# A change to a kernel

A Trainium2 kernel in raw Bass. Each change is traced through the code before it is run; then its result is given, and at the end why.

## The inputs

From the reference program:

~~~python
D_MODEL = 2048
BATCH = 1
SEQ = 256
DEPTH = 1
HEAD_DIM = 128
ROPE_THETA = 10000.0
NORM_EPS = 1e-6
Q_BLOCK = 128
NEG_INF = -1e30
TINY = 1e-30
NSA_HEADS = 8
NSA_KV_GROUPS = 2
NSA_HPG = NSA_HEADS // NSA_KV_GROUPS
CMP_BLOCK = 32
CMP_STRIDE = 16
CMP_HIDDEN = 256
SEL_BLOCK = 64
SEL_TOPK = 16
SEL_Q_CHUNK = 32
FORCED_SCORE = 1e4
WINDOW = 512
FOX_HEADS = 8
PEER_HEADS = 8
PEER_N_KEYS = 128
PEER_N_EXPERTS = PEER_N_KEYS * PEER_N_KEYS
PEER_KEY_DIM = 256
PEER_HALF = PEER_KEY_DIM // 2
PEER_TOPK = 16
PEER_TOKEN_CHUNK = 128
NSA_Q_W = NSA_HEADS * HEAD_DIM
NSA_KV_W = NSA_KV_GROUPS * HEAD_DIM
NSA_GATE_W = 3 * NSA_HEADS
FOX_W = FOX_HEADS * HEAD_DIM
IN_WIDTHS = (NSA_Q_W, NSA_KV_W, NSA_KV_W, NSA_KV_W, NSA_KV_W, NSA_KV_W, NSA_KV_W, NSA_GATE_W, FOX_W, FOX_W, FOX_W, FOX_HEADS, D_MODEL, D_MODEL)
IN_TOTAL = sum(IN_WIDTHS)
kernel_name = 'nsa_fox_peer_hybrid_block'
_drawn_inputs = setup_inputs
def setup_inputs(seed: int = 0) -> dict:
    key = jax.random.key(seed)
    ks = jax.random.split(key, 24)
    f32 = jnp.float32
    def nrm(k, shape, scale):
        return jax.random.normal(k, shape, f32) * scale
    return {
        'x': nrm(ks[0], (BATCH, SEQ, D_MODEL), 1.0),
        'norm_mix_gain': 1.0 + nrm(ks[1], (DEPTH, D_MODEL), 0.05),
        'w_in': nrm(ks[2], (DEPTH, D_MODEL, IN_TOTAL), D_MODEL ** -0.5),
        'nsa_gate_bias': nrm(ks[3], (DEPTH, NSA_GATE_W), 0.1),
        'fox_forget_bias': 3.0 + nrm(ks[4], (DEPTH, FOX_HEADS), 0.5),
        'merge_gate_bias': nrm(ks[5], (DEPTH, 2 * D_MODEL), 0.1),
        'k_cmp_pos': nrm(ks[6], (DEPTH, CMP_BLOCK, HEAD_DIM), 0.1),
        'k_cmp_w1': nrm(ks[7], (DEPTH, CMP_BLOCK * HEAD_DIM, CMP_HIDDEN), (CMP_BLOCK * HEAD_DIM) ** -0.5),
        'k_cmp_w2': nrm(ks[8], (DEPTH, CMP_HIDDEN, HEAD_DIM), CMP_HIDDEN ** -0.5),
        'v_cmp_pos': nrm(ks[9], (DEPTH, CMP_BLOCK, HEAD_DIM), 0.1),
        'v_cmp_w1': nrm(ks[10], (DEPTH, CMP_BLOCK * HEAD_DIM, CMP_HIDDEN), (CMP_BLOCK * HEAD_DIM) ** -0.5),
        'v_cmp_w2': nrm(ks[11], (DEPTH, CMP_HIDDEN, HEAD_DIM), CMP_HIDDEN ** -0.5),
        'w_up_nsa': nrm(ks[12], (DEPTH, NSA_Q_W, D_MODEL), NSA_Q_W ** -0.5),
        'w_up_fox': nrm(ks[13], (DEPTH, FOX_W, D_MODEL), FOX_W ** -0.5),
        'w_out': nrm(ks[14], (DEPTH, D_MODEL, D_MODEL), D_MODEL ** -0.5),
        'norm_ffn_gain': 1.0 + nrm(ks[15], (DEPTH, D_MODEL), 0.05),
        'peer_w_query': nrm(ks[16], (DEPTH, D_MODEL, PEER_HEADS * PEER_KEY_DIM), D_MODEL ** -0.5),
        'peer_sub_keys_1': nrm(ks[17], (DEPTH, PEER_HEADS, PEER_N_KEYS, PEER_HALF), PEER_HALF ** -0.5),
        'peer_sub_keys_2': nrm(ks[18], (DEPTH, PEER_HEADS, PEER_N_KEYS, PEER_HALF), PEER_HALF ** -0.5),
        'peer_expert_down': nrm(ks[19], (DEPTH, PEER_N_EXPERTS, D_MODEL), D_MODEL ** -0.5),
        'peer_expert_up': nrm(ks[20], (DEPTH, PEER_N_EXPERTS, D_MODEL), 0.5),
        'norm_final_gain': 1.0 + nrm(ks[21], (D_MODEL,), 0.05),
    }
def setup_inputs(seed=0):
    import zlib
    import numpy as np
    out = dict(_drawn_inputs(seed))
    spreads = {}
    factors = {'nsa_gate_bias': 2.92, 'k_cmp_pos': 4.273}
    for name, (base, spread) in spreads.items():
        noise = np.random.default_rng([zlib.crc32(name.encode()), seed]).standard_normal(out[name].shape)
        drawn = base * np.exp(spread * noise) if base else spread * noise
        out[name] = jnp.asarray(drawn.astype(out[name].dtype))
    for name, factor in factors.items():
        out[name] = (out[name] * factor).astype(out[name].dtype)
    return out
~~~

## The kernel

This version passes the check below. Parts that the changes do not touch are left out, as marked.

~~~python
from contextlib import ExitStack
import numpy as np
import concourse.bass as bass
from concourse import mybir
F32 = mybir.dt.float32
F32R = mybir.dt.float32r
U32 = mybir.dt.uint32
ALU = mybir.AluOpType
ACT = mybir.ActivationFunctionType
AX_X = mybir.AxisListType.X
P = 128
SEQ = 256
D = 2048
HALVES = SEQ // P
HD = 128
ROT = HD // 2
KC = D // P
NSA_H, GROUPS, HPG = 8, 2, 4
FOX_H = 8
CMP_STRIDE, CMP_BLOCK, CMP_HID = 16, 32, 256
NCMP = SEQ // CMP_STRIDE - CMP_BLOCK // CMP_STRIDE + 1
SCALE = float(HD) ** -0.5
# ... lines 23 to 25 left out
GELU_C0, GELU_C1 = 0.7978845608028654, 0.044715
PEER_H, NKEYS, TOPK = 8, 128, 16
SLOTS = PEER_H * TOPK
LOWEST = -3.0e38
# ... lines 30 to 32 left out
CT = {}
def _columns():
    at = 0
# ... lines 36 to 42 left out
def const_table():
    t = np.zeros((P, NCONST + NKEYS), np.float32)
    t[:, NCONST:] = np.arange(NKEYS)
    def put(name, a):
        lo, hi = CT[name]
# ... lines 48 to 57 left out
    end = np.arange(NCMP) * CMP_STRIDE + CMP_BLOCK - 1
# ... lines 59 to 71 left out
KPP = 4
GATES0, UPS0, OUT0, QRY0, NBLK = 11, 19, 23, 27, 31
# ... lines 74 to 76 left out
UNITS = [("fox", h) for h in range(FOX_H)] + [(b, h) for h in range(NSA_H) for b in ("sel", "win")]
NU = len(UNITS)
NSETUP, NLATE = 6, 6
# ... lines 80 to 88 stand in the diff
          k_cmp_w2, v_cmp_pos, v_cmp_w1, v_cmp_w2, w_up_nsa, w_up_fox, w_out, norm_ffn_gain, peer_w_query,
          peer_sub_keys_1, peer_sub_keys_2, peer_expert_down, peer_expert_up, norm_final_gain, consts, out):
    with ExitStack() as ctx:
        def sem(name):
            return ctx.enter_context(nc.semaphore(name))
        base = -(-nc.sbuf_base // 512) * 512
        def at(name, shape, kb, dt=F32):
            n = int(np.prod(shape[1:])) * 4
            assert base + kb * 1024 + n <= nc.sbuf_usable_end, name
            return nc.alloc_sbuf_tensor_at(name, shape, dt, offset=int(base + kb * 1024))
        ct = at("ct", [P, NCONST], 0)
        cols = at("cols", [P, P], 4.5)
        rows = at("rows", [64, 2, P], 5)
# ... lines 102 to 104 left out
        cut = [0]
# ... lines 106 to 114 left out
        def const(name, parts=P):
            lo, hi = CT[name]
            return ct[0:parts, lo:hi]
        ident = const("ident")
# ... lines 119 to 130 left out
        final_row = at("final_row", [P, D], 10)
# ... lines 132 to 136 left out
        xres = at("xres", [P, HALVES, D], 138)
# ... lines 138 to 143 left out
        xn = at("xn", [P, HALVES, D], 162)
# ... lines 145 to 156 left out
        down_rows = [at(f"down_rows{r}", [P, D], 42 + 8 * r if r < 4 else 8 * r - 22) for r in range(RING)]
# ... lines 158 to 161 left out
        val = at("val", [P, HALVES, PEER_H, 2, TOPK], 160)
        ind = at("ind", [P, HALVES, PEER_H, 2, TOPK], 198, U32)
        top = at("top", [P, HALVES, PEER_H, TOPK], 200)
        pos = at("pos", [P, HALVES, PEER_H, TOPK], 201, U32)
        gw = at("gw", [P, HALVES, PEER_H, TOPK], 202)
        eidx = at("eidx", [P, HALVES, SLOTS], 203, U32)
# ... lines 168 to 186 stand in the diff
        ss4 = tile(HALVES, 4)
        wsum = tile(2, PEER_H)
        rms = tile(3 * HALVES)
        rstd = tile(3 * HALVES)
        eps = tile(1)
# ... lines 192 to 217 left out
        psum = ctx.enter_context(nc.psum_tensor("psum", [P, 8, 512], F32))
# ... lines 219 to 227 left out
        act_seq = sem("act_seq")
# ... lines 229 to 236 left out
        squares = sem("squares")
# ... lines 238 to 275 left out
        lo_done = sem("lo_done")
        piece_used = sem("piece_used")
# ... lines 278 to 295 left out
        keyT_done = sem("keyT_done")
        ks_ps = sem("ks_ps")
        topk_read = sem("topk_read")
# ... lines 299 to 311 stand in the diff
        inner_done = sem("inner_done")
        tanh_done = sem("tanh_done")
        w_done = sem("w_done")
        w_ps = sem("w_ps")
        wT_done = sem("wT_done")
        dist_done = sem("dist_done")
        oh2_ready = sem("oh2_ready")
# ... lines 319 to 325 stand in the diff
        c_lo_done = sem("c_lo_done")
        half_summed = sem("half_summed")
        chunk_used = sem("chunk_used")
        row_loaded = sem("row_loaded")
        x2_done = sem("x2_done")
        y_done = sem("y_done")
# ... lines 332 to 340 left out
        def f32(a):
            return a.bitcast(F32)
# ... lines 343 to 347 left out
        SCORE_BANKS = ((2, 3, 6, 7), (4, 5, 6, 7))
# ... lines 349 to 354 left out
        def v_of(kind, h, kb):
            if kind == "fox":
                return vf[:, kb, h * HD:(h + 1) * HD]
            return kvsw[:, kb, ("sel", "win").index(kind), GROUPS + h // HPG, :]
        def head_slot(kind, h):
            return h if kind == "fox" else FOX_H + h
        def o_place(hs):
# ... lines 362 to 367 stand in the diff
            sp.dma_start(x_in[:, 0, :], x_v[:, 0, :]).then_inc(x_loaded[0], 16)
            sp.dma_start(x_in[:, 1, :], x_v[:, 1, :]).then_inc(x_loaded[1], 16)
            for dst, src in ((rows[0:32, 0, :], merge_gate_bias[0].rearrange("(c p) -> c p", p=P)),
                             (rows[32:48, 0, :], norm_mix_gain[0].rearrange("(c p) -> c p", p=P)),
                             (rows[48:64, 0, :], norm_ffn_gain[0].rearrange("(c p) -> c p", p=P)),
                             (rows[0:32, 1, :], k_cmp_pos[0]), (rows[32:64, 1, :], v_cmp_pos[0])):
                sp.dma_start(dst, src).then_inc(setup_loaded, 16)
            def load(b, src, first=False):
                for p in range(PIECES):
                    if not first:
                        sp.wait_ge(lo_done, 4 * (b - 1) + p + 1)
                    sp.dma_start(raw[:, p], src(p)).then_inc(raw_loaded[p], 16)
            def w_in_piece(col):
                return lambda p: w_in_v[:, KPP * p:KPP * p + KPP, col]
            for b in range(GATES0):
                col = W_IN_COL[b]
                if b == CMP_AFTER + 1:
                    for kv, w1 in enumerate((k_cmp_w1, v_cmp_w1)):
                        w1_v = w1[0].rearrange("(r d) h -> d r h", d=HD)
                        for p in range(PIECES):
                            if kv == 0:
                                sp.wait_ge(lo_done, 4 * (b - 1) + p + 1)
                            else:
                                sp.wait_ge(cmp_used, p + 1)
                            sp.dma_start(raw[:, p].rearrange("p k n -> p (k n)").rearrange("p (r h) -> p r h", h=CMP_HID),
                                         w1_v[:, 8 * p:8 * p + 8, :]).then_inc(raw_loaded[p], 16)
                    for p in range(PIECES):
                        sp.wait_ge(cmp_used, PIECES + p + 1)
                        sp.dma_start(raw[:, p], w_in_piece(slice(col, col + 512))(p)).then_inc(raw_loaded[p], 16)
# ... lines 397 to 400 left out
            for c in range(4):
                cs = slice(512 * c, 512 * c + 512)
                load(UPS0 + c, lambda p: (w_un_v if p < 2 else w_uf_v)[:, KPP * (p % 2):KPP * (p % 2) + KPP, cs])
            sp.wait_ge(o_hi_done, 16)
            sp.dma_start(xres[:], x_v).then_inc(xres_loaded, 16)
            for c in range(4):
                cs = slice(512 * c, 512 * c + 512)
                load(OUT0 + c, lambda p: w_out_v[:, KPP * p:KPP * p + KPP, cs])
            for c in range(4):
                cs = slice(512 * c, 512 * c + 512)
# ... lines 411 to 423 stand in the diff
                    sp.wait_ge(y_done, 2 * half + q + 1)
                    sp.dma_start(out_v[:, half, cs], xn[:, half, cs]).then_inc(stored, 16)
            sp.wait_ge(stored, 2 * 16 * HALVES)
        @block.tensor
        def _(pe):
            def mm(*a, **k):
                return nc.tensor.matmul(*a, skip_group_check=True, **k)
            pe.wait_ge(setup_loaded, 16 * NSETUP)
            nc.tensor.transpose(psum[:, 7, 0:64], rows[:, 0, :], ident[0:64, 0:64])
            nc.tensor.transpose(psum[:, 7, 64:128], rows[:, 1, :], ident[0:64, 0:64]).then_inc(cols_ps, 1)
# ... lines 434 to 443 left out
            def nat_piece(hi, lo, p, banks, n=512, kpp=KPP, w0=0):
                for k in range(kpp):
                    kk = kpp * p + k
                    for half in range(HALVES):
# ... lines 448 to 451 left out
                        last = mm(o, act_lo[:, kk, t], hi[:, k, :], start=False, stop=kk == KC - 1)
                return last
            def tr_piece(hi, lo, ahi, alo, k0, bank, nk):
                for k in range(KPP):
                    kk = k0 + k
                    for c in range(4):
                        o = psum[:, bank + c // 2, (c % 2) * SEQ:(c % 2 + 1) * SEQ]
                        cs = slice(c * P, (c + 1) * P)
                        first = kk == 0 and c % 2 == 0
# ... lines 461 to 684 left out
            def key_scores(half, pair):
                for j in range(4 * pair, 4 * pair + 4):
                    last = mm(psum[:, SCORE_BANKS[half][pair], (j % 4) * NKEYS:(j % 4 + 1) * NKEYS],
                              qT[:, j, half * P:(half + 1) * P], keysT[:, j, :], start=True, stop=True)
                return last
            def scores_behind(c):
                def behind(p):
                    if p == 0:
                        pe.wait_ge(actA, QRY0 + c - 8)
                        pe.wait_ge(dveA, QRY0 + c - 8)
                        key_scores(0, c - 1).then_inc(ks_ps, 1)
# ... lines 696 to 702 left out
            pe.wait_ge(actA, NBLK - 8)
            pe.wait_ge(dveA, NBLK - 8)
            key_scores(0, 3).then_inc(ks_ps, 1)
            pe.wait_ge(topk_read, 4)
            for pair in range(4):
                last = key_scores(1, pair)
            last.then_inc(ks_ps, 1)
            def numbers_T(half):
                pe.wait_ge(num_done, half + 1)
                if half > 0:
                    pe.wait_ge(numT_done, half)
                for l in range(2):
                    ins = nc.tensor.transpose(psum[:, 0, l * P:(l + 1) * P], key12[:, l, :], ident)
                ins.then_inc(num_ps, 1)
            def weights_T(half):
# ... lines 718 to 736 stand in the diff
                for q in range(2):
                    spread(i * 2 + q, 0, q)
            weights_T(1)
            with pe.Fori(NB // 2, NB) as i:
                for q in range(2):
# ... lines 742 to 766 stand in the diff
            def seq(ins):
                ins.then_inc(pool_seq, 1)
                n[0] += 1
            def rope(x1, x2, cos, sin, t1, t2, done, count):
                tt = nc.gpsimd.tensor_tensor
                seq(tt(t1, x1, sin, ALU.mult))
# ... lines 773 to 779 left out
                tt(x2, x2, t1, ALU.add).then_inc(done, 1)
                pool.wait_ge(done, count)
            def table(name, heads):
# ... lines 783 to 794 left out
            def ctable(name):
                return const(name, NCMP).unsqueeze(1).to_broadcast([NCMP, GROUPS, ROT])
            pool.wait_ge(kc_done, 1)
            rope(kc[:, :, 0:ROT], kc[:, :, ROT:HD], ctable("cosc"), ctable("sinc"), crt[:, 0], crt[:, 1], kcr_done, 1)
            pool.wait_ge(abT_done, 1)
            pool.wait_ge(cmp_used, 8)
# ... lines 801 to 833 stand in the diff
            n = [0]
            def seq(ins):
                ins.then_inc(act_seq, 1)
                n[0] += 1
# ... lines 838 to 840 left out
            def norm_stats(src, junk, i, half):
                seq(A(junk[:, half, :], src[:, half, :], ACT.Square, accum_out=ss[:, i:i + 1]))
                act.wait_ge(act_seq, n[0])
                A(rms[:, i:i + 1], ss[:, i:i + 1], ACT.Sqrt, bias=eps[:, 0:1], scale=1.0 / D).then_inc(squares, 1)
            def split_x(n0, gain, q):
                for k in range(4 * q, 4 * q + 4):
                    act.wait_ge(xT_ps, n0 + k + 1)
                    A(act_hi[:, k, :], psum[:, X_BANKS[n0 > 0][k % 4], 0:SEQ], ACT.Copy,
                      scale=cols[:, gain + k:gain + k + 1]).then_inc(act_hi_done, 1)
# ... lines 850 to 853 left out
            def ld(dst, src):
                act.dma_start(dst, src).then_inc(late_loaded, 16)
# ... lines 856 to 1022 left out
            def part_squares(c):
                act.wait_ge(dveA, OUT0 + c - 7)
                for half in range(HALVES):
                    ins = A(xn[:, half, 512 * c:512 * c + 512], xres[:, half, 512 * c:512 * c + 512], ACT.Square,
                            accum_out=ss4[:, half, c:c + 1])
# ... lines 1028 to 1033 left out
            for f in range(4):
                act.wait_ge(keyT_ps, f + 1)
                nc.scalar.copy(keysT[:, 4 * f:4 * f + 4, :].rearrange("p j k -> p (j k)"), psum[:, 6 + f % 2, :]).then_inc(keyT_done, 1)
            part_squares(3)
            act.wait_ge(ms_done, 1)
            A(rms[:, HALVES:2 * HALVES], ss[:, HALVES:2 * HALVES], ACT.Sqrt, bias=eps[:, 0:1],
              scale=1.0 / D).then_inc(squares, 1)
# ... lines 1041 to 1054 left out
                hi_piece(b, 3)
            evac(NBLK - 1)
            def soft_exp_of(i, half, h0, h1):
# ... lines 1058 to 1065 stand in the diff
                    soft_exp_of(k + 1, half, h, h + 2)
            def numbers_out(half):
                act.wait_ge(num_ps, half + 1)
# ... lines 1069 to 1089 stand in the diff
                nc.scalar.copy(W[:, 1 - half, :, bass.ds(t0, BT)].rearrange("p i t -> p t i"),
                               psum[:, 2 + par, :].rearrange("p (t i) -> p t i", i=NKEYS)).then_inc(W_out, 1)
            soft_pairs(range(0, 4))
            numbers_out(0)
            soft_pairs(range(4, 6))
            gelu_tanh_of(0)
            weights_out(0)
            soft_pairs(range(6, 8))
            numbers_out(1)
            for q in range(2):
                one_hots(q, 0, q, BT * q, first=True)
            with act.Fori(0, NB // 2 - 1) as i:
                for q in range(2):
                    spread_out(i * 2 + q, 0, q, i * (2 * BT) + BT * q)
# ... lines 1104 to 1120 stand in the diff
                one_hots(NB + q, 1, q, BT * q)
            with act.Fori(NB // 2, NB - 1) as i:
                for q in range(2):
                    spread_out(i * 2 + q, 1, q, i * (2 * BT) + (BT * q - P))
                    one_hots(i * 2 + (q + 2), 1, q, i * (2 * BT) + (BT * (q + 2) - P))
# ... lines 1126 to 1138 stand in the diff
        @block.vector
        def _(dve):
            V = nc.vector
            tt, ts, stt = V.tensor_tensor, V.tensor_scalar, V.scalar_tensor_tensor
            n = [0]
            def seq(ins):
                ins.then_inc(dve_seq, 1)
                n[0] += 1
            def settle():
                dve.wait_ge(dve_seq, n[0])
# ... lines 1149 to 1151 left out
            V.memset(eps, EPS).then_inc(const_done, 1)
            def inverse_rms(i0, count):
                dve.wait_ge(squares, count)
                seq(V.reciprocal(rstd[:, i0:i0 + HALVES], rms[:, i0:i0 + HALVES]))
                settle()
            def scale_rows(dst, src, i0, q):
                cs = slice(512 * q, 512 * q + 512)
# ... lines 1159 to 1161 left out
            def lo_x(n0, gain, q):
                for k in range(4 * q, 4 * q + 4):
                    dve.wait_ge(act_hi_done, n0 + k + 1)
                    stt(act_lo[:, k, :], psum[:, X_BANKS[n0 > 0][k % 4], 0:SEQ], cols[:, gain + k:gain + k + 1],
                        f32(act_hi[:, k, :]), ALU.mult, ALU.subtract).then_inc(act_lo_done, 1)
# ... lines 1167 to 1414 left out
            def topk_end(half, h0, h1):
# ... lines 1416 to 1430 left out
                oh = onehot[:, hs].rearrange("p h s c -> p (h s) c")
# ... lines 1432 to 1442 left out
                V.tensor_copy(eidx[:, half, ks], eidf[:, ks]).then_inc(eidx_done, 1)
                if h1 == PEER_H:
                    V.sem_inc(num_done, 1)
            def topk_weights(count, half, h0, h1):
                hs = slice(h0, h1)
# ... lines 1448 to 1458 left out
            V.tensor_reduce(ss[:, HALVES:2 * HALVES], ss4[:], AX_X, ALU.add).then_inc(ms_done, 1)
# ... lines 1460 to 1463 left out
            scale_rows(xn, xres, HALVES, 2)
            lo_piece(QRY0, 1)
            lo_x(KC, FFN_G, 1)
            scale_rows(xn, xres, HALVES, 3)
            def with_gain(half):
# ... lines 1469 to 1479 stand in the diff
            lo_piece(QRY0, 3)
            with_gain(0)
            for c in (1, 2):
# ... lines 1483 to 1494 left out
                dve.wait_ge(ks_ps, c)
                top_lists(0, 2 * c - 2)
                lo_piece(b, 3)
                top_lists(0, 2 * c - 1)
# ... lines 1499 to 1563 stand in the diff
                else:
                    k, part = ((G - 2) // 3 + 2, (G - 2) % 3) if G < 8 else ((G - 8) // 3 + 4, (G - 8) % 3)
                half, h = k // 4, 2 * (k % 4)
                if part == 0:
                    dve.wait_ge(ks_ps, 4 if half == 0 else 5)
                    top_lists(half, h)
                    top_lists(half, h + 1)
                elif part == 1:
                    top_sums(half, h)
                    top_sums(half, h + 1)
# ... lines 1574 to 1616 stand in the diff
        'norm_final_gain']
def kernel(**inputs):
# ... lines 1619 to 1626 left out
    table = const_table()
# ... lines 1628 to 1633 left out
~~~

## The check

Each version is built for the chip and then run in the instruction-level simulator with its race detector on. The run must end, and the outputs must be finite and agree with the reference within bounds. A version can fail by a data race, a semaphore race, a deadlock, NaN or inf, wrong values, a read of memory that it has not written, or a refusal by the build. The simulator fills memory that was never written with NaN and refuses most reads of bytes that still belong to an earlier tile.

## Change 1, to the kernel above

~~~diff
--- before.py
+++ after.py
@@ -80,9 +80,15 @@
 P_RING = 4
 GS = 8
 GPH = SLOTS // GS
-NG = HALVES * GPH
-GPP = 2 * TOPK // GS
 RING = 8
+LATE_H = 5
+DENSE = (SLOTS, LATE_H * TOPK)
+LATE = SLOTS - DENSE[1]
+NG = (DENSE[0] + DENSE[1]) // GS
+SPREAD_G = 20
+LATE_C0 = 18
+LATE_RING = 4
+LATE_A = 32
 BT = 4
 NB = P // BT
 def build(nc, x, norm_mix_gain, w_in, nsa_gate_bias, fox_forget_bias, merge_gate_bias, k_cmp_pos, k_cmp_w1,
@@ -168,19 +174,21 @@
         pab = at("pab", [P, 2, PEER_H, TOPK], 204, U32)
         pabf = at("pabf", [P, 2, PEER_H, TOPK], 205)
         indf = at("indf", [P, PEER_H, 2, TOPK], 206)
-        acc = at("acc", [P, GS], 207)
-        idx_stage = at("idx_stage", [P, 2, GS], 207.25, U32)
         numT = at("numT", [P, HALVES, 2, P], 0.5)
         dots = at("dots", [P, HALVES, SLOTS], 2.5)
         iota128 = at("iota128", [P, NKEYS], 3.5)
         wT = at("wT", [P, P], 4.5)
         W = at("W", [P, HALVES, NKEYS, P], 10)
-        oh = [at("oh0", [P, 2, 2, BT, NKEYS], 178), at("oh1", [P, 2, 2, BT, NKEYS], 170)]
-        u_raw = at("u_raw", [P, 2, D], 154)
+        oh = at("oh", [P, 2, 2, BT, NKEYS], 186)
+        U_AT = (154, 162, 194, 138)
+        u_raw = [at(f"u_raw{r}", [P, D], kb) for r, kb in enumerate(U_AT)]
+        u_lo = [at(f"u_lo{r}", [P, D], kb, F32R) for r, kb in enumerate(U_AT)]
         u_hi = at("u_hi", [P, 2, D], 178, F32R)
-        u_lo = [at("u_lo0", [P, D], 194, F32R), at("u_lo1", [P, D], 170, F32R)]
         c_hi = at("c_hi", [P, 2, HALVES, P], 204, F32R)
-        c_lo = [at("c_lo0", [P, HALVES, P], 206, F32R), at("c_lo1", [P, HALVES, P], 203, F32R)]
+        c_lo = [at("c_lo0", [P, HALVES, P], 206, F32R), at("c_lo1", [P, HALVES, P], 5, F32R)]
+        late_rows = [at(f"late_rows{r}", [P, D], kb) for r, kb in enumerate((10, 74, 18, 82))]
+        LATE_FREE = (16, 16, 32, 32)
+        late_g = at("late_g", [P, 2, LATE], 0.5)
         key12 = at("key12", [P, 2, SLOTS], 5)
         eidf = at("eidf", [P, SLOTS], 6)
         ss = tile(3 * HALVES)
@@ -299,13 +307,13 @@
         soft_in = sem("soft_in")
         soft_exp = sem("soft_exp")
         eidx_done = sem("eidx_done")
-        idx_copied = sem("idx_copied")
-        turn = sem("turn")
+        xres_in = sem("xres_in")
+        late_in = [sem(f"late_in{r}") for r in range(LATE_RING)]
+        late_used = sem("late_used")
         down_in = [sem(f"down_in{r}") for r in range(RING)]
         down_used = sem("down_used")
         gelu_in = sem("gelu_in")
         gelu_tanh = sem("gelu_tanh")
-        acc_out = sem("acc_out")
         num_done = sem("num_done")
         num_ps = sem("num_ps")
         numT_done = sem("numT_done")
@@ -319,7 +327,7 @@
         oh_ready = sem("oh_ready")
         W_ps = sem("W_ps")
         W_out = sem("W_out")
-        u_loaded = [sem(f"u_loaded{r}") for r in range(2)]
+        u_loaded = [sem(f"u_loaded{r}") for r in range(4)]
         u_hi_done = sem("u_hi_done")
         u_lo_done = sem("u_lo_done")
         c_hi_done = sem("c_hi_done")
@@ -362,6 +370,14 @@
             return NSA_H + hs if hs < FOX_H else hs - FOX_H
         def last_unit(hs):
             return hs if hs < FOX_H else FOX_H + 2 * (hs - FOX_H) + 1
+        def late_slot(j):
+            return j % 2 if j < 16 else j % LATE_RING
+        def late_turn(j):
+            return sum(late_slot(k) == late_slot(j) for k in range(j + 1))
+        def late_before(j):
+            return max(k for k in range(j) if late_slot(k) == late_slot(j))
+        def late_first(r):
+            return min(k for k in range(2 * LATE) if late_slot(k) == r)
         block = ctx.enter_context(nc.Block())
         @block.sync
         def _(sp):
@@ -411,13 +427,15 @@
                 load(QRY0 + c, lambda p: w_q_v[:, KPP * p:KPP * p + KPP, cs])
             up_v = peer_expert_up[0].rearrange("(c p) d -> p c d", p=P)
             sp.wait_ge(eidx_done, 8)
-            sp.wait_ge(down_used, SLOTS)
-            for q in range(2):
-                sp.dma_start(u_raw[:, q, :], up_v[:, q, :]).then_inc(u_loaded[q], 16)
-            with sp.Fori(1, NKEYS // 2) as i:
-                for q in range(2):
-                    sp.wait_ge(u_lo_done, i * 2 + (q - 1))
-                    sp.dma_start(u_raw[:, q, :], up_v[:, bass.ds(i * 2 + q, 1), :].rearrange("p o d -> p (o d)")).then_inc(u_loaded[q], 16)
+            for i in range(NKEYS):
+                if i == 1:
+                    sp.wait_ge(down_used, SLOTS)
+                if i == 3:
+                    sp.wait_ge(xres_in, 1)
+                if i >= 4:
+                    sp.wait_ge(chunk_used, i - 3)
+                sp.dma_start(u_raw[i % 4][:], up_v[:, i, :]).then_inc(u_loaded[i % 4], 16)
+            sp.wait_ge(late_used, 2 * LATE)
             sp.dma_start(final_row[:], norm_final_gain.unsqueeze(0).partition_broadcast(P)).then_inc(row_loaded, 16)
             for half in range(HALVES):
                 for q, cs in enumerate(OUT_COLS):
@@ -718,19 +736,24 @@
                 pe.wait_ge(w_done, half + 1)
                 if half > 0:
                     pe.wait_ge(wT_done, half)
-                nc.tensor.transpose(psum[:, 1, 0:P], gw[:, half].rearrange("p h s -> p (h s)"), ident).then_inc(w_ps, 1)
+                n = DENSE[half]
+                nc.tensor.transpose(psum[0:n, 1, 0:P], gw[:, half].rearrange("p h s -> p (h s)")[:, 0:n], ident).then_inc(w_ps, 1)
             def spread(b, half, par, first=False):
                 pe.wait_ge(oh_ready, b + 1)
                 pe.wait_ge(oh2_ready, b + 1)
                 if not first:
                     pe.wait_ge(W_out, b - 1)
                 for q in range(BT):
-                    ins = mm(psum[:, 2 + par, q * P:(q + 1) * P], oh[half][:, 0, par, q, :], oh[half][:, 1, par, q, :],
-                             start=True, stop=True)
+                    ins = mm(psum[:, 2 + par, q * P:(q + 1) * P], oh[0:DENSE[half], 0, par, q, :],
+                             oh[0:DENSE[half], 1, par, q, :], start=True, stop=True)
                 ins.then_inc(W_ps, 1)
             numbers_T(0)
             weights_T(0)
             numbers_T(1)
+            pe.wait_ge(topk_read, 5)
+            for c in range(4):
+                last = mm(psum[:, 4 + c, :], ident, xres[:, 0, 512 * c:512 * c + 512], start=True, stop=False)
+            last.then_inc(xres_in, 1)
             spread(0, 0, 0, first=True)
             spread(1, 0, 1, first=True)
             with pe.Fori(1, NB // 2) as i:
@@ -742,25 +765,24 @@
                     spread(i * 2 + q, 1, q)
             pe.wait_ge(W_out, 2 * NB)
             pe.wait_ge(wT_done, 2)
-            pe.wait_ge(topk_read, 5)
             def up_chunk(i, q, first=False, end=False):
                 pe.wait_ge(u_lo_done, i + 1)
                 pe.wait_ge(c_lo_done, i + 1)
                 for half in range(HALVES):
-                    hi, lo = c_hi[:, q, 1 - half, :], c_lo[q][:, 1 - half, :]
+                    hi, lo = c_hi[:, q % 2, 1 - half, :], c_lo[q % 2][:, 1 - half, :]
                     for c in range(4):
-                        o, n = psum[:, 4 * half + c, :], slice(512 * c, 512 * c + 512)
-                        mm(o, hi, u_hi[:, q, n], start=first, stop=False)
+                        o, n = psum[:, 4 * (1 - half) + c, :], slice(512 * c, 512 * c + 512)
+                        mm(o, hi, u_hi[:, q % 2, n], start=first and half == 1, stop=False)
                         mm(o, hi, u_lo[q][:, n], start=False, stop=False)
-                        last = mm(o, lo, u_hi[:, q, n], start=False, stop=end)
+                        last = mm(o, lo, u_hi[:, q % 2, n], start=False, stop=end)
                     last.then_inc(half_summed if half == 0 else chunk_used, 1)
-            up_chunk(0, 0, first=True)
-            up_chunk(1, 1)
-            with pe.Fori(1, NKEYS // 2 - 1) as i:
-                for q in range(2):
-                    up_chunk(i * 2 + q, q)
-            up_chunk(NKEYS - 2, 0)
-            up_chunk(NKEYS - 1, 1, end=True)
+            for q in range(4):
+                up_chunk(q, q, first=q == 0)
+            with pe.Fori(1, NKEYS // 4 - 1) as i:
+                for q in range(4):
+                    up_chunk(i * 4 + q, q)
+            for q in range(4):
+                up_chunk(NKEYS - 4 + q, q, end=q == 3)
         @block.gpsimd
         def _(pool):
             n = [0]
@@ -801,33 +823,29 @@
             asel = const("augsel", 2 * FOX_H)
             for h in range(FOX_H):
                 nc.gpsimd.tensor_scalar(aug[:, h, :], abT[:, 0, :], asel[:, h:h + 1], None, ALU.mult).then_inc(aug_done, 1)
-            places = eidx[:].rearrange("p h s -> p (h s)")
-            def gather_group(G, par, first=False):
-                for s in range(GS):
-                    if not first:
-                        pool.wait_ge(down_used, G * GS + (s - RING + 1))
-                        pool.sem_inc(turn, 1)
-                    elif s < 4:
-                        pool.wait_ge(lo_done, 4 * (NBLK - 1) + s + 1)
-                    else:
-                        pool.wait_ge(piece_used, 4 * NBLK)
-                    if s == 0:
-                        nc.gpsimd.tensor_copy(idx_stage[:, par], places[:, 0:GS] if first else
-                                              places[:, bass.ds(G * GS, GS)]).then_inc(idx_copied, 1)
-                        pool.wait_ge(idx_copied, G + 1)
-                        if not first:
-                            pool.sem_inc(turn, 1)
-                    nc.gpsimd.indirect_dma_start(
-                        down_rows[s][:], None, peer_expert_down[0],
-                        bass.IndirectOffsetOnAxis(ap=idx_stage[:, par, s:s + 1], axis=0)).then_inc(down_in[s], 16)
-            for pair in range(HALVES * PEER_H // 2):
-                pool.wait_ge(eidx_done, pair + 1)
-                if pair == 0:
-                    gather_group(0, 0, first=True)
-                    gather_group(1, 1)
-                with pool.Fori(max(GPP * pair // 2, 1), GPP * (pair + 1) // 2) as i:
-                    for q in range(2):
-                        gather_group(i * 2 + q, q)
+            def gather(rows, table, half, slot, landed):
+                nc.gpsimd.indirect_dma_start(rows[:], None, table, bass.IndirectOffsetOnAxis(
+                    ap=eidx[:, half, slot:slot + 1], axis=0)).then_inc(landed, 16)
+            for t in range(NG * GS):
+                half, slot = t // SLOTS, t % SLOTS
+                if slot % (2 * TOPK) == 0:
+                    pool.wait_ge(eidx_done, t // (2 * TOPK) + 1)
+                if t >= RING:
+                    pool.wait_ge(down_used, t - RING + 1)
+                elif t < 4:
+                    pool.wait_ge(lo_done, 4 * (NBLK - 1) + t + 1)
+                else:
+                    pool.wait_ge(piece_used, 4 * NBLK)
+                gather(down_rows[t % RING], peer_expert_down[0], half, slot, down_in[t % RING])
+            pool.wait_ge(eidx_done, HALVES * PEER_H // 2)
+            for j in range(2 * LATE):
+                r = late_slot(j)
+                if j == late_first(r):
+                    pool.wait_ge(c_lo_done, LATE_FREE[r])
+                else:
+                    pool.wait_ge(late_used, late_before(j) + 1)
+                gather(late_rows[r], (peer_expert_down if j < LATE else peer_expert_up)[0], 1, DENSE[1] + j % LATE,
+                       late_in[r])
         @block.scalar
         def _(act):
             A = nc.scalar.activation
@@ -1058,8 +1076,16 @@
                 act.wait_ge(soft_in, i)
                 A(gw[:, half, h0:h1], gw[:, half, h0:h1], ACT.Exp).then_inc(soft_exp, 1)
             def final_stats(half):
-                act.wait_ge(x2_done, half + 1)
-                norm_stats(xres, xn, 2 * HALVES + half, half)
+                i = 2 * HALVES + half
+                if half == 0:
+                    act.wait_ge(half_summed, NKEYS)
+                    src = psum[:, 4:8, :].rearrange("p k n -> p (k n)")
+                else:
+                    act.wait_ge(x2_done, 1)
+                    src = xres[:, 1, :]
+                seq(A(xn[:, half, :], src, ACT.Square, accum_out=ss[:, i:i + 1]))
+                act.wait_ge(act_seq, n[0])
+                A(rms[:, i:i + 1], ss[:, i:i + 1], ACT.Sqrt, bias=eps[:, 0:1], scale=1.0 / D).then_inc(squares, 1)
             def soft_pairs(pairs):
                 for k in pairs:
                     half, h = k // 4, 2 * (k % 4)
@@ -1069,21 +1095,26 @@
                 nc.scalar.copy(numT[:, half].rearrange("p l t -> p (l t)"), psum[:, 0, 0:2 * P]).then_inc(numT_done, 1)
             def gelu_tanh_of(half):
                 act.wait_ge(inner_done, half + 1)
-                A(pabf[:, 1], pabf[:, 0], ACT.Tanh, scale=GELU_C0).then_inc(tanh_done, 1)
+                hs = slice(0, DENSE[half] // TOPK)
+                A(pabf[:, 1, hs], pabf[:, 0, hs], ACT.Tanh, scale=GELU_C0).then_inc(tanh_done, 1)
+            def late_tanh(turn, lo, hi):
+                act.wait_ge(inner_done, HALVES + turn)
+                A(late_g[:, 1, lo:hi], late_g[:, 0, lo:hi], ACT.Tanh, scale=GELU_C0).then_inc(tanh_done, 1)
             def weights_out(half):
                 act.wait_ge(w_ps, half + 1)
-                nc.scalar.copy(wT[:], psum[:, 1, 0:P]).then_inc(wT_done, 1)
+                nc.scalar.copy(wT[0:DENSE[half]], psum[0:DENSE[half], 1, 0:P]).then_inc(wT_done, 1)
             def one_hots(b, half, par, t0, first=False):
                 if not first:
                     act.wait_ge(W_ps, b - 1)
                 qs = range(BT - ACT_TOKENS[half], BT)
+                k = DENSE[half]
                 for q in qs:
-                    A(oh[half][:, 0, par, q, :], iota128[:], ACT.Abs, bias=numT[:, half, 1, bass.ds(t0 + q, 1)],
+                    A(oh[0:k, 0, par, q, :], iota128[0:k], ACT.Abs, bias=numT[0:k, half, 1, bass.ds(t0 + q, 1)],
                       scale=-1.0).then_inc(dist_done, 1)
                 for q in qs:
                     before = b * ACT_TOKENS[0] if half == 0 else b * ACT_TOKENS[1] + NB * (ACT_TOKENS[0] - ACT_TOKENS[1])
                     act.wait_ge(dist_done, before + (q - qs[0] + 1))
-                    ins = A(oh[half][:, 0, par, q, :], oh[half][:, 0, par, q, :], ACT.Relu, bias=1.0, scale=-1.0)
+                    ins = A(oh[0:k, 0, par, q, :], oh[0:k, 0, par, q, :], ACT.Relu, bias=1.0, scale=-1.0)
                 ins.then_inc(oh2_ready, 1)
             def spread_out(b, half, par, t0):
                 act.wait_ge(W_ps, b + 1)
@@ -1104,17 +1135,19 @@
                     one_hots(i * 2 + (q + 2), 0, q, i * (2 * BT) + BT * (q + 2))
             for q in range(2):
                 spread_out(NB - 2 + q, 0, q, P - 2 * BT + BT * q)
-            def u_high(i, q, turn_, first=False):
-                act.wait_ge(u_loaded[q], turn_ * 16)
-                if not first:
+            def u_high(i):
+                act.wait_ge(u_loaded[i % 4], 16 * (i // 4 + 1))
+                if i == 1:
+                    act.wait_ge(W_ps, 2 * NB)
+                if i >= 2:
                     act.wait_ge(chunk_used, i - 1)
-                nc.scalar.copy(u_hi[:, q, :], u_raw[:, q, :]).then_inc(u_hi_done, 1)
-            def c_high(i, q):
-                w = W[:, :, bass.ds(i, 1), :].rearrange("p h o t -> p h (o t)")
-                nc.scalar.copy(c_hi[:, q], w).then_inc(c_hi_done, 1)
+                nc.scalar.copy(u_hi[:, i % 2, :], u_raw[i % 4][:]).then_inc(u_hi_done, 1)
+            def c_high(i):
+                if i >= 2:
+                    act.wait_ge(chunk_used, i - 1)
+                nc.scalar.copy(c_hi[:, i % 2], W[:, :, i, :]).then_inc(c_hi_done, 1)
             act.wait_ge(ks_ps, 5)
-            u_high(0, 0, 1, first=True)
-            u_high(1, 1, 1, first=True)
+            u_high(0)
             gelu_tanh_of(1)
             weights_out(1)
             for q in range(2):
@@ -1126,13 +1159,16 @@
             for q in range(2):
                 spread_out(2 * NB - 2 + q, 1, q, P - 2 * BT + BT * q)
             act.wait_ge(W_out, 2 * NB)
-            c_high(0, 0)
-            c_high(1, 1)
-            with act.Fori(1, NKEYS // 2) as i:
-                for q in range(2):
-                    act.wait_ge(chunk_used, i * 2 + (q - 1))
-                    c_high(i * 2 + q, q)
-                    u_high(i * 2 + q, q, i + 1)
+            c_high(0)
+            u_high(1)
+            c_high(1)
+            for i in range(2, NKEYS):
+                c_high(i)
+                u_high(i)
+                if i == LATE_C0 + LATE_A + 1:
+                    late_tanh(1, 0, LATE_A)
+                if i == LATE_C0 + LATE + 1:
+                    late_tanh(2, LATE_A, LATE)
             sqrt_table()
             for half in range(HALVES):
                 final_stats(half)
@@ -1469,11 +1505,13 @@
                 dve.wait_ge(fin_loaded, 32)
                 dve.wait_ge(xT_ps, 2 * KC)
                 seq(tt(xn[:, half, :], xn[:, half, :], ffn_row[:], ALU.mult))
-            def dot(G, half, s):
+            def row_dot(rows, half, slot):
+                return V.tensor_tensor_reduce(out=rows[:], in0=rows[:], in1=xn[:, half, :], scale=1.0, scalar=0.0,
+                                              op0=ALU.mult, op1=ALU.add, accum_out=dots[:, half, slot:slot + 1])
+            def dot(G, s):
+                t = G * GS + s
                 dve.wait_ge(down_in[s], G * 16 + 16)
-                V.tensor_tensor_reduce(out=down_rows[s][:], in0=down_rows[s][:],
-                                       in1=xn[:, half, :], scale=1.0, scalar=0.0, op0=ALU.mult, op1=ALU.add,
-                                       accum_out=acc[:, s:s + 1]).then_inc(down_used, 1)
+                row_dot(down_rows[s], t // SLOTS, t % SLOTS).then_inc(down_used, 1)
             lo_x(KC, FFN_G, 2)
             lo_piece(QRY0, 2)
             lo_x(KC, FFN_G, 3)
@@ -1499,65 +1537,79 @@
             lo_piece(NBLK - 1, 0)
             evac(NBLK - 2)
             lo_piece(NBLK - 1, 1)
-            dot(0, 0, 0)
+            dot(0, 0)
             lo_piece(NBLK - 1, 2)
-            dot(0, 0, 1)
+            dot(0, 1)
             lo_piece(NBLK - 1, 3)
-            dot(0, 0, 2)
-            dot(0, 0, 3)
+            dot(0, 2)
+            dot(0, 3)
             evac(NBLK - 1)
             topk_weights(1, 0, 0, 2)
-            all_dots = dots[:].rearrange("p h s -> p (h s)")
-            def group(G, half, begun=0):
-                if begun == 0:
-                    dve.wait_ge(acc_out, G)
-                for s in range(begun, GS):
-                    dot(G, half, s)
-                dve.wait_ge(down_used, G * GS + GS)
-                V.tensor_copy(all_dots[:, bass.ds(G * GS, GS)], acc[:]).then_inc(acc_out, 1)
+            def gelu_inner(half, lo, hi, g1, g2):
+                a = dots[:, half, lo:hi]
+                seq(tt(g1, a, a, ALU.mult))
+                settle()
+                seq(ts(g2, g1, GELU_C1, 1.0, ALU.mult, ALU.add))
+                settle()
+                tt(g1, g2, a, ALU.mult).then_inc(inner_done, 1)
+            def gelu_outer(turn, half, lo, hi, g1, g2, done):
+                a = dots[:, half, lo:hi]
+                g = gw[:, half].rearrange("p h s -> p (h s)")[:, lo:hi]
+                dve.wait_ge(tanh_done, turn)
+                seq(stt(g1, g2, 1.0, a, ALU.add, ALU.mult))
+                settle()
+                stt(g, g1, 0.5, g, ALU.mult, ALU.mult).then_inc(done, 1)
             def weights(half):
-                dve.wait_ge(acc_out, GPH * (half + 1))
-                a = dots[:, half, :].rearrange("p (h s) -> p h s", s=TOPK)
-                g1, g2 = pabf[:, 0], pabf[:, 1]
-                seq(tt(g1, a, a, ALU.mult))
-                settle()
-                seq(ts(g2, g1, GELU_C1, 1.0, ALU.mult, ALU.add))
-                settle()
-                tt(g1, g2, a, ALU.mult).then_inc(inner_done, 1)
-                dve.wait_ge(tanh_done, half + 1)
-                seq(stt(g1, g2, 1.0, a, ALU.add, ALU.mult))
-                settle()
-                stt(gw[:, half], g1, 0.5, gw[:, half], ALU.mult, ALU.mult).then_inc(w_done, 1)
+                dve.wait_ge(down_used, SLOTS * half + DENSE[half])
+                g1, g2 = (pabf[:, l].rearrange("p h s -> p (h s)")[:, 0:DENSE[half]] for l in range(2))
+                gelu_inner(half, 0, DENSE[half], g1, g2)
+                gelu_outer(half + 1, half, 0, DENSE[half], g1, g2, w_done)
             def one_hots(b, half, par, t0, first=False):
                 mine = BT - ACT_TOKENS[half]
                 if not first:
                     dve.wait_ge(W_ps, b - 1)
+                k = DENSE[half]
                 if mine:
-                    n2 = numT[:, half, 1, bass.ds(t0, mine)].unsqueeze(2).to_broadcast([P, mine, NKEYS])
-                    tt(oh[half][:, 0, par, 0:mine], iota128[:].unsqueeze(1).to_broadcast([P, mine, NKEYS]), n2, ALU.is_equal)
+                    n2 = numT[0:k, half, 1, bass.ds(t0, mine)].unsqueeze(2).to_broadcast([k, mine, NKEYS])
+                    tt(oh[0:k, 0, par, 0:mine], iota128[0:k].unsqueeze(1).to_broadcast([k, mine, NKEYS]), n2, ALU.is_equal)
                 for q in range(BT):
-                    ins = ts(oh[half][:, 1, par, q, :], iota128[:], numT[:, half, 0, bass.ds(t0 + q, 1)],
-                             wT[:, bass.ds(t0 + q, 1)], ALU.is_equal, ALU.mult)
+                    ins = ts(oh[0:k, 1, par, q, :], iota128[0:k], numT[0:k, half, 0, bass.ds(t0 + q, 1)],
+                             wT[0:k, bass.ds(t0 + q, 1)], ALU.is_equal, ALU.mult)
                 ins.then_inc(oh_ready, 1)
-            def u_low(i, q):
+            def u_low(i):
                 dve.wait_ge(u_hi_done, i + 1)
-                tt(u_lo[q][:], u_raw[:, q, :], f32(u_hi[:, q, :]), ALU.subtract).then_inc(u_lo_done, 1)
-            def c_low(i, q):
+                tt(u_lo[i % 4][:], u_raw[i % 4][:], f32(u_hi[:, i % 2, :]), ALU.subtract).then_inc(u_lo_done, 1)
+            def c_low(i):
                 dve.wait_ge(c_hi_done, i + 1)
-                w = W[:, :, bass.ds(i, 1), :].rearrange("p h o t -> p h (o t)")
-                tt(c_lo[q][:], w, f32(c_hi[:, q]), ALU.subtract).then_inc(c_lo_done, 1)
-            def residual(half):
-                dve.wait_ge(half_summed if half == 0 else chunk_used, NKEYS)
-                tt(xres[:, half, :], psum[:, 4 * half:4 * half + 4, :].rearrange("p k n -> p (k n)"),
-                   xres[:, half, :], ALU.add).then_inc(x2_done, 1)
+                tt(c_lo[i % 2][:], W[:, :, i, :], f32(c_hi[:, i % 2]), ALU.subtract).then_inc(c_lo_done, 1)
+            def late_dot(j):
+                r = late_slot(j)
+                dve.wait_ge(late_in[r], 16 * late_turn(j))
+                row_dot(late_rows[r], 1, DENSE[1] + j).then_inc(late_used, 1)
+            def late_add(j):
+                r, slot = late_slot(j), DENSE[1] + j - LATE
+                w = gw[:, 1].rearrange("p h s -> p (h s)")[:, slot:slot + 1]
+                dve.wait_ge(late_in[r], 16 * late_turn(j))
+                dve.wait_ge(late_used, j)
+                stt(xres[:, 1, :], late_rows[r][:], w, xres[:, 1, :], ALU.mult, ALU.add).then_inc(late_used, 1)
+            def late_inner(lo, hi):
+                dve.wait_ge(late_used, hi)
+                gelu_inner(1, DENSE[1] + lo, DENSE[1] + hi, late_g[:, 0, lo:hi], late_g[:, 1, lo:hi])
+            def late_weights(turn, lo, hi):
+                gelu_outer(HALVES + turn, 1, DENSE[1] + lo, DENSE[1] + hi, late_g[:, 0, lo:hi], late_g[:, 1, lo:hi], w_done)
+                dve.wait_ge(w_done, HALVES + turn)
+            def residual():
+                dve.wait_ge(chunk_used, NKEYS)
+                tt(xres[:, 1, :], psum[:, 0:4, :].rearrange("p k n -> p (k n)"), xres[:, 1, :], ALU.add).then_inc(x2_done, 1)
             def final(half):
                 dve.wait_ge(squares, 3 + half)
                 i = 2 * HALVES + half
                 seq(V.reciprocal(rstd[:, i:i + 1], rms[:, i:i + 1]))
                 settle()
                 dve.wait_ge(row_loaded, 16)
+                x2 = psum[:, 4:8, :].rearrange("p k n -> p (k n)") if half == 0 else xres[:, 1, :]
                 for cs in OUT_COLS:
-                    stt(xn[:, half, cs], xres[:, half, cs], rstd[:, i:i + 1], final_row[:, cs], ALU.mult, ALU.mult).then_inc(y_done, 1)
+                    stt(xn[:, half, cs], x2[:, cs], rstd[:, i:i + 1], final_row[:, cs], ALU.mult, ALU.mult).then_inc(y_done, 1)
             def between(G):
                 if G < 2:
                     k, part = 1, G + 1
@@ -1574,43 +1626,50 @@
                 else:
                     topk_end(half, h, h + 2)
                     topk_weights(k + 1, half, h, h + 2)
-            for G in range(20):
-                group(G, G // GPH, begun=4 if G == 0 else 0)
-                if G == GPH - 1:
+            for G in range(NG):
+                if G == SPREAD_G:
+                    dve.wait_ge(numT_done, 2)
+                    dve.wait_ge(wT_done, 1)
+                for q in range(4 if G == 0 else 0, GS):
+                    dot(G, q)
+                    if G >= SPREAD_G:
+                        t, n_ = GS * (G - SPREAD_G) + q, GS * (NG - SPREAD_G)
+                        for b in range(NB * t // n_, NB * (t + 1) // n_):
+                            one_hots(b, 0, b % 2, BT * b, first=b < 2)
+                if G == SLOTS // GS - 1:
                     between(G)
                     weights(0)
-                else:
+                elif G < SPREAD_G:
                     between(G)
-            dve.wait_ge(numT_done, 2)
-            dve.wait_ge(wT_done, 1)
-            group(20, 1)
-            for q in range(4):
-                one_hots(q, 0, q % 2, BT * q, first=q < 2)
-            with dve.Fori(21, 28) as i:
-                group(i, 1)
-                for q in range(4):
-                    one_hots(i * 4 + (q - 80), 0, q % 2, i * (4 * BT) + (BT * q - 20 * 4 * BT))
-            with dve.Fori(28, NG - 1) as i:
-                group(i, 1)
-            u_low(0, 0)
-            group(NG - 1, 1)
+                if G == NG - 2:
+                    u_low(0)
             weights(1)
             dve.wait_ge(wT_done, 2)
             with dve.Fori(NB // 2, NB) as i:
                 for q in range(2):
                     one_hots(i * 2 + q, 1, q, i * (2 * BT) + (BT * q - P))
             dve.wait_ge(W_ps, 2 * NB)
-            c_low(0, 0)
-            u_low(1, 1)
-            c_low(1, 1)
-            with dve.Fori(1, NKEYS // 2) as i:
-                for q in range(2):
-                    c_low(i * 2 + q, q)
-                    u_low(i * 2 + q, q)
-            for half in range(HALVES):
-                residual(half)
-            for half in range(HALVES):
-                final(half)
+            c_low(0)
+            for i in range(1, NKEYS):
+                c_low(i)
+                u_low(i)
+                j = i - LATE_C0
+                if 0 <= j < LATE:
+                    late_dot(j)
+                elif LATE <= j < 2 * LATE:
+                    late_add(j)
+                if j == LATE_A:
+                    late_inner(0, LATE_A)
+                if j == LATE_A + 3:
+                    late_weights(1, 0, LATE_A)
+                if j == LATE:
+                    late_inner(LATE_A, LATE)
+                if j == LATE + 3:
+                    late_weights(2, LATE_A, LATE)
+            dve.wait_ge(late_used, 2 * LATE)
+            final(0)
+            residual()
+            final(1)
 _INS = ['x', 'norm_mix_gain', 'w_in', 'nsa_gate_bias', 'fox_forget_bias', 'merge_gate_bias', 'k_cmp_pos', 'k_cmp_w1',
         'k_cmp_w2', 'v_cmp_pos', 'v_cmp_w1', 'v_cmp_w2', 'w_up_nsa', 'w_up_fox', 'w_out', 'norm_ffn_gain',
         'peer_w_query', 'peer_sub_keys_1', 'peer_sub_keys_2', 'peer_expert_down', 'peer_expert_up',
~~~

### Trace

1. The diff, hunk by hunk.
 - Constants: LATE_H=5, DENSE=(128, 80), LATE=48, NG=(128+80)//8=26, SPREAD_G=20, LATE_C0=18, LATE_A=32.
 - Buffers: one `oh` at 186; four `u_raw`/`u_lo` pairs at 154, 162, 194, 138; `c_lo[1]` at 5; `late_rows` at 10, 74, 18, 82; `late_g` at 0.5. `acc` and `idx_stage` go.
 - Semaphores: `xres_in`, `late_in`, `late_used` new; `turn`, `acc_out`, `idx_copied` gone; four `u_loaded`.
 - Late slot helpers.
 - SP: a static loop of 128 expert-up loads.
 - PE: `weights_T` and `spread` cut to DENSE[half] partitions; identity matmuls put xres half 0 in banks 4-7; `up_chunk` swaps bank halves and cycles over four buffers.
 - Pool: static gathers, then 96 late ones.
 - ACT: `final_stats` reads PSUM for half 0; `late_tanh`; `u_high` and `c_high` static.
 - DVE: dots written directly, gelu helpers, late dots and adds, one-hots interleaved with dots for G>=20, `u_low(0)` at G==NG-2.

2. Buffer overlaps. `oh` is 2*2*4*128*4 = 8192 bytes, 186-194 KiB, the same bytes as `u_hi[:, 1]` (`u_hi` is 178-194). `u_high(1)` waits `W_ps` 64, so every spread matmul has read `oh`. `u_hi[:, 0]` at 178-186 does not meet it. `u_raw[1]` at 162 is xn half 0; its load waits `down_used` 128, the last half-0 dot. `u_raw[3]` at 138 is xres half 0; its load waits `xres_in`. `u_raw[2]` (194-202) covers ind, top and pos; it waits `eidx_done` 8, which follows the last `topk_end`. Whether `topk_weights` reads top afterwards stands in left-out lines.

3. Down gathers. Gather t waits `down_used` t-7, meaning dot t-8 has finished with slot t%8: t=8 needs 1, t=100 needs 93, t=207 needs 200. `dot(G, s)` waits `down_in[s]` 16(G+1). Index waits: t=192 needs `eidx_done` 7, and topk for that pair ends in `between(16)`, before the dots of G=24. These counts agree.

4. PE start of banks 4-7. The identity matmuls have start=True over all 512 columns and 128 partitions, after `topk_read` 5. `up_chunk` half 0 uses `c_hi[..., 1, :]`, and `W[:, 1]` holds half 0, into banks 4-7 with start False. Half 1 goes to banks 0-3 with start=True on the first matmul of each bank. By the Trainium skill's PSUM page, only the first matmul of a group clears the written-bits, and that holds in each bank here. The order is right.

5. Half 0 one-hots on DVE. At G=20 DVE waits `numT_done` 2 and `wT_done` 1. The loop is `t, n_ = GS * (G - SPREAD_G) + q, GS * (NG - SPREAD_G)`, so n_ = 8*6 = 48, and `for b in range(NB * t // n_, NB * (t + 1) // n_)` with NB=32.
 - First: t=0 gives range(0, 0); t=1 gives range(0, 1), b=0; t=2 gives range(1, 2), b=1.
 - Middle, end of G=22: t=23 gives range(15, 16), b=15.
 - End of G=24: t=39 gives range(26, 26), empty. Batches 0 to 25 have been issued.
 - G=25: t=40..47 gives b=26..31.
 One-hots 26 to 31 therefore belong to the last group alone.

6. What stands between G=24 and G=25 on DVE: `if G == NG - 2: u_low(0)`, and NG-2 = 24. It sits after the q loop of G=24, before that of G=25. `u_low(0)` opens with `dve.wait_ge(u_hi_done, i + 1)`, which is `u_hi_done` >= 1. The question is whether ACT can raise that count with only 26 batches made.

7. `u_hi_done` is raised only in `u_high`. The first call on ACT is `u_high(0)`, after `act.wait_ge(ks_ps, 5)`. In ACT's stream this follows the whole loop `act.Fori(0, NB // 2 - 1)`, with `spread_out` for batches 0 to 29, and then `spread_out(NB - 2 + q, 0, q, ...)` for 30 and 31. The diff prints these lines contiguously, so no unseen call lies between. Each `spread_out(b)` begins `act.wait_ge(W_ps, b + 1)`.

8. `W_ps` is raised on PE by `spread(b)`, which waits `oh_ready` b+1. `oh_ready` comes from DVE's `one_hots`, one per batch. With batches 0 to 25 issued, `oh_ready` reaches 26, `spread(25)` runs and `W_ps` reaches 26. `spread(26)` needs `oh_ready` 27. ACT's `spread_out(26)` needs `W_ps` 27. DVE's `u_low(0)` needs `u_hi_done` 1, which ACT issues only after `spread_out(31)` with `W_ps` 32. DVE cannot reach G=25's one-hots.

9. Can ACT pass its waits another way? ACT's own one-hots raise `oh2_ready`, but PE also waits `oh_ready`. Nothing else raises `W_ps` or `oh_ready`. Could the DVE wait be passed over? It stands in DVE's instruction stream, and the Trainium skill's PSUM page gives the VectorE queue as strict FIFO. The ring is closed: DVE on ACT, ACT on PE, PE on DVE. The removed code placed `u_low(0, 0)` after the loop ending at group 27, where batches 0 to 31 (20..27, four each) had all been issued, so it did not have this ring.

10. Late part, had it been reached. `late_rows[0]` and `[1]` cover W indices 0-15 of each half and wait `c_lo_done` 16; `[2]` and `[3]` cover 16-31 and wait 32. Late dot 0 is at i=18, dot 18 at i=36 after `c_low(31)`. `late_inner` at i=50 and ACT's `late_tanh` at i=51 precede `late_weights` at i=53; the second turn falls at 66, 67 and 69. Each `late_add(j)` waits `late_used` j, ordering the sums in xres half 1. The last is j=95 at i=113. These counts close.

11. Finish. `final_stats(0)` reads banks 4-7 after `half_summed` 128, while PE may still write banks 0-3: separate banks. Its junk write to xn half 0 lies on `u_lo[1]`, last read by chunk 125, already past.

12. Weighing. Possible memory hazards in left-out topk lines are minor and unproven. The ring of steps 6 to 9 involves no timing: 26 batches issued, 32 required before `u_high(0)`. DVE, ACT and PE are forecast to stop at batch 26 on every schedule, and the run to end as a deadlock.

Verdict before the run: it deadlocks (chance of passing: 3 in 100).

### Result

The version deadlocked.

~~~text
DeadlockException: Deadlock detected!
simulate(): machine quiescent with 17 timeline(s) still parked — deadlock:
  core 0 I-10279: parked on SemWait { wait: SyncWait { sync_type: semaphore, id: 221, ant_name: Some("u_hi_done"), wait_mode: sem_ge_imm, wait_value: Some(1), wait_reg: None }, receive_overhead_ns: 7 }
  core 0 I-11305: parked on SemWait { wait: SyncWait { sync_type: semaphore, id: 215, ant_name: Some("W_ps"), wait_mode: sem_ge_reg, wait_value: None, wait_reg: Some("Activation_tmp_7503") }, receive_overhead_ns: 4 }
  core 0 I-406: parked on SemWait { wait: SyncWait { sync_type: semaphore, id: 226, ant_name: Some("chunk_used"), wait_mode: sem_ge_imm, wait_value: Some(1), wait_reg: None }, receive_overhead_ns: 0 }
[cut]
~~~

## Trying a fix

Steps 5 to 9 already give this ring. DVE is parked on "u_hi_done" at 1, which is `u_low(0)`, and the Activation wait on "W_ps" is `spread_out`. "chunk_used" at 1 fits SP's load 4, held downstream. The message is cut. The call must follow batch 31.

~~~diff
--- before.py
+++ after.py
@@ -1642,5 +1642,5 @@
                 elif G < SPREAD_G:
                     between(G)
-                if G == NG - 2:
+                if G == NG - 1:
                     u_low(0)
             weights(1)
~~~

After the dots of G=25 all 32 batches are issued, so PE and ACT reach `spread_out(31)` and `u_high(0)` without DVE, and `weights(1)` still follows `u_low(0)`, matching ACT's order. Nothing beyond the ring has run yet: the load of `u_raw[2]` over `top` after `eidx_done` 8 may race with left-out lines of `topk_weights`, and the late rows and PSUM residual are untried. Their printed counts close, so a pass is more likely than not. Chance of passing: 75 in 100.

The patched version passed the check.

The pass confirms that the ring is gone; the patched version was not run on a chip. The patch cures it by moving `u_low(0)` behind the dots and one-hots of G = 25. "The call must follow batch 31" holds only while ACT's order stays as it is: by the printed waits, `u_high(0)` moved ahead of ACT's half-0 one-hots would also open the ring (what lay in those bytes before stands partly in left-out lines). "Nothing beyond the ring has run yet: the load of `u_raw[2]`" is false as to that load: SP was at load 4, past load 2. The `topk_weights` risk was a guess at left-out lines.

## Why change 1 failed

The rule comes from the code: each engine's program meets its waits in order, so whatever an engine must issue before another can signal has to stand ahead of its wait for that signal. Before the change this held, because the loop that ended at group 27 had issued every half-0 batch ahead of `u_low(0, 0)`. A chip would hang likewise (not run).

The trace in hindsight. The forecast of a deadlock was right, by the real cause. Steps 5 to 9 decided it, and they hold. Recounted: t = 39 gives range(26, 26), t = 40 to 47 give 26 to 31, and the late indices 18, 36, 50, 51, 53, 66, 67, 69 and 113 hold. Step 2 left open whether left-out `topk_weights` lines read `top` after the `u_raw[2]` load may start; the patched version keeps that load's waits and the race detector did not object, which settles it for the simulator only.

To carry over. When producer batches are spread across a longer loop, count how many have been issued at each foreign wait inside that loop, and check that the awaited engine does not need the remaining batches before it signals.
